# A change to a kernel

A Trainium2 kernel in Tile. Each change is traced through the code before it is run; then its result is given, and at the end why.

## The inputs

From the reference program:

~~~python
D_MODEL = 1024
BATCH = 1
SEQ = 256
DEPTH = 2
HEAD_DIM = 64
ATTN_HEADS = 8
ATTN_WIDTH = ATTN_HEADS * HEAD_DIM
GLA_HEADS = 4
GLA_DK = 64
GLA_DV = 128
GLA_K_WIDTH = GLA_HEADS * GLA_DK
GLA_V_WIDTH = GLA_HEADS * GLA_DV
GLA_GATE_RANK = 16
GLA_TAU = 16.0
GLA_CHUNK = 64
MIX_WIDTH = ATTN_WIDTH + GLA_V_WIDTH
IN_WIDTH = 3 * ATTN_WIDTH + 2 * GLA_K_WIDTH + 2 * GLA_V_WIDTH + GLA_GATE_RANK
D_FF = -(-8 * D_MODEL // (3 * 256)) * 256
ROPE_THETA = 500000.0
ROPE_DIM = HEAD_DIM // 4
DILATED_PATTERNS = ((128, 1), (512, 4), (2048, 16))
N_PATTERNS = len(DILATED_PATTERNS)
N_KEYS = DILATED_PATTERNS[0][0] // DILATED_PATTERNS[0][1] + 1
Q_BLOCK = 128
RMS_EPS = 1e-6
kernel_name = "hymba_dilated_gla_hybrid"
F32 = jnp.float32
_drawn_inputs = setup_inputs
def setup_inputs(seed: int = 0) -> dict:
    key = jax.random.key(seed)
    ks = jax.random.split(key, 16)
    L, D = DEPTH, D_MODEL
    def nrm(k, shape, fan_in):
        return jax.random.normal(k, shape, F32) * (fan_in ** -0.5)
    def gain(k, shape):
        return 1.0 + 0.05 * jax.random.normal(k, shape, F32)
    return {
        "x": jax.random.normal(ks[0], (BATCH, SEQ, D), F32),
        "mix_pre_norm": gain(ks[1], (L, D)),
        "mix_post_norm": gain(ks[2], (L, D)),
        "ffn_pre_norm": gain(ks[3], (L, D)),
        "ffn_post_norm": gain(ks[4], (L, D)),
        "w_in": nrm(ks[5], (L, D, IN_WIDTH), D),
        "gla_w_gate_up": nrm(ks[6], (L, GLA_GATE_RANK, GLA_K_WIDTH), GLA_GATE_RANK),
        "gla_b_gate": 0.1 * jax.random.normal(ks[7], (L, GLA_K_WIDTH), F32),
        "gla_out_norm": gain(ks[8], (L, GLA_V_WIDTH)),
        "attn_out_norm": gain(ks[9], (L, ATTN_WIDTH)),
        "w_out": nrm(ks[10], (L, MIX_WIDTH, D), MIX_WIDTH),
        "w_gate": nrm(ks[11], (L, D, D_FF), D),
        "w_up": nrm(ks[12], (L, D, D_FF), D),
        "w_down": nrm(ks[13], (L, D_FF, D), D_FF),
    }
def setup_inputs(seed=0):
    import zlib
    import numpy as np
    out = dict(_drawn_inputs(seed))
    spreads = {}
    factors = {}
    for name, (base, spread) in spreads.items():
        noise = np.random.default_rng([zlib.crc32(name.encode()), seed]).standard_normal(out[name].shape)
        drawn = base * np.exp(spread * noise) if base else spread * noise
        out[name] = __import__('jax').numpy.asarray(drawn.astype(out[name].dtype))
    for name, factor in factors.items():
        out[name] = (out[name] * factor).astype(out[name].dtype)
    return out
~~~

## The kernel

This version passes the check below.

~~~python
import math
from contextlib import ExitStack
import numpy as np
import concourse.bacc as bacc
import concourse.bass as bass
import concourse.tile as tile
from concourse import mybir
from concourse._compat import with_exitstack
from concourse.bass_utils import run_bass_kernel_spmd
from concourse.masks import make_identity
F32 = mybir.dt.float32
R32 = mybir.dt.float32r
I32 = mybir.dt.int32
AF = mybir.ActivationFunctionType
ALU = mybir.AluOpType
PSUM = bass.MemoryType.PSUM
P = 128
S = 256
D = 1024
L = 2
H = 8
HD = 64
AW = 512
GH = 4
GDK = 64
GDV = 128
RANK = 16
CH = 64
IN_W = 3088
DFF = 2816
ROPE = 16
TAU = 16.0
EPS = 1e-6
NEG = -1e30
LEVELS = (16, 8, 4, 2, 1)
FF_CHUNKS = (512, 512, 512, 512, 384, 384)
AHEAD = 6
LOAD_STEPS = 5
NW = 9
NRAW = 3
NWARM = 6
UNITS0 = [(n, j) for n in ("gqk", "aq", "ak", "gr", "gv", "av") for j in range(2)]
UNITS1 = [("gqk", 0), ("aq", 0), ("gqk", 1), ("aq", 1)] + UNITS0[4:]
DELAY = {
    "pre_tp": 1, "post_var": 2, "post_add": 1,
    "gla_tp": 1, "gla_z": 2, "gla_ls": 2, "gla_dve": 1, "gla_gram": 1,
    "go_mm": 1, "go_sq": 1, "go_var": 2, "go_r": 1, "go_tp": 1,
    "gate1": 2, "gate2": 1, "gate3": 1,
    "rope": 1, "rope_tp": 2, "score0": 1, "score_sm": 1, "prob_tp": 3, "group": 2,
    "ao_mm": 1, "ao_n": 1, "ao_sq": 1, "ao_var": 1, "ao_r": 1, "ao_tp": 1,
    "hid_tp": 2, "hid_tp_late": 17,
}
class Pacer:
    def __init__(self):
        self.now = 0
        self.tasks = []
        self.pumps = []
    def spawn(self, gen, delay=0):
        if delay > 0:
            self.tasks.append([self.now + delay, len(self.tasks), gen])
        else:
            self._advance(gen)
    def _advance(self, gen):
        for d in gen:
            if d > 0:
                self.tasks.append([self.now + d, len(self.tasks), gen])
                return
    def step(self):
        self.now += 1
        due = [t for t in self.tasks if t[0] <= self.now]
        self.tasks = [t for t in self.tasks if t[0] > self.now]
        for t in sorted(due, key=lambda t: (t[0], t[1])):
            self._advance(t[2])
        for p in self.pumps:
            p()
@with_exitstack
def trunk(ctx: ExitStack, tc: tile.TileContext, io: dict):
    nc = tc.nc
    const = ctx.enter_context(tc.tile_pool(name="const", bufs=1))
    wpool = ctx.enter_context(tc.tile_pool(name="wpool", bufs=NW))
    sb = ctx.enter_context(tc.tile_pool(name="sb", bufs=2))
    ps = ctx.enter_context(tc.tile_pool(name="ps", bufs=2, space=PSUM))
    ctx.enter_context(tc.manual_schedule())
    pace = Pacer()
    def bank(tag, name):
        return ps.tile([P, 512], F32, tag=tag, bufs={"mm": 2, "tp": 2, "ac": 4}[tag], name=name)
    def t2(name):
        return sb.tile([P, 512], F32, tag="t2", bufs=5, name=name)
    def small(name, n=1):
        return sb.tile([P, n], F32, tag="small", bufs=20, name=name)
    queue = []
    def add(key, srcs, rows, n):
        step = max(1, 1056 // n)
        for k0 in range(0, rows, step):
            queue.append((key, k0, min(step, rows - k0), n, srcs))
    for l in range(L):
        w_in, w_out = io["w_in"][l], io["w_out"][l]
        add((l, "gqk"), [w_in[:, 1536:2048], w_in[:, 3072:3088]], 8, 528)
        for name, c0 in (("aq", 0), ("ak", 512), ("gr", 2560), ("gv", 2048), ("av", 1024)):
            add((l, name), [w_in[:, c0:c0 + 512]], 8, 512)
        add((l, "wo_g"), [w_out[512:1024, :]], 4, 1024)
        add((l, "wo_a"), [w_out[0:512, :]], 4, 1024)
        f0 = 0
        for c, fw in enumerate(FF_CHUNKS):
            add((l, "gate", c), [io["w_gate"][l][:, f0:f0 + fw]], 8, fw)
            add((l, "up", c), [io["w_up"][l][:, f0:f0 + fw]], 8, fw)
            if c:
                add((l, "down", c - 1), [io["w_down"][l][f0 - FF_CHUNKS[c - 1]:f0, :]],
                    FF_CHUNKS[c - 1] // P, 1024)
            f0 += fw
        last = len(FF_CHUNKS) - 1
        add((l, "down", last), [io["w_down"][l][f0 - FF_CHUNKS[last]:f0, :]],
            FF_CHUNKS[last] // P, 1024)
    where = {}
    for i, q in enumerate(queue):
        where.setdefault(q[0], []).append(i)
    raws, parts, issued = [], [], []
    uses = [0] * len(queue)
    freed = [None] * len(queue)
    front = [0]
    def load_next():
        key, k0, kk, n, srcs = queue[len(raws)]
        raw = wpool.tile([P, kk, n], F32, tag="raw", bufs=NRAW, name="raw")
        c0 = 0
        for src in srcs:
            w = src.shape[1]
            nc.sync.dma_start(raw[:, :, c0:c0 + w],
                              src[k0 * P:(k0 + kk) * P, :].rearrange("(k p) n -> p k n", p=P))
            c0 += w
        raws.append(raw)
        issued.append(pace.now)
    def split_next():
        key, k0, kk, n, srcs = queue[len(parts)]
        raw = raws[len(parts)]
        hi = wpool.tile([P, kk, n], R32, tag="wh", name="wh")
        lo = wpool.tile([P, kk, n], R32, tag="wl", name="wl")
        nc.scalar.activation(hi, raw, AF.Copy)
        nc.vector.tensor_tensor(lo, raw, hi.bitcast(F32), op=ALU.subtract)
        parts.append((hi, lo))
    def can_split():
        i = len(parts)
        if i >= len(queue) or i >= len(raws):
            return False
        if pace.now - issued[i] < LOAD_STEPS:
            return False
        return i < NW or (freed[i - NW] is not None and freed[i - NW] < pace.now)
    def pump():
        if can_split() and len(parts) <= front[0] + AHEAD:
            split_next()
        while len(raws) < len(queue) and len(raws) < len(parts) + NRAW:
            load_next()
    def need(i):
        front[0] = max(front[0], i)
        while len(parts) <= i:
            if len(raws) <= i:
                load_next()
            split_next()
        return parts[i]
    def project(key, xt, outs, first=True, last=True, col_outer=False):
        idx = where[key]
        steps = []
        for i in idx:
            _, k0, kk, n, _ = queue[i]
            for k in range(kk):
                for o in range(len(outs)):
                    steps.append((o if col_outer else 0, i, k0, k, o))
        if col_outer:
            steps.sort()
        nk = sum(queue[i][2] for i in idx)
        cols, c = [], 0
        for o in outs:
            cols.append(slice(c, c + o.shape[-1]))
            c += o.shape[-1]
        left = {i: queue[i][2] * len(outs) for i in idx}
        for _, i, k0, k, o in steps:
            hi, lo = need(i)
            xh, xl = xt[k0 + k]
            w_h, w_l = hi[:, k, cols[o]], lo[:, k, cols[o]]
            f = first and k0 + k == 0
            e = last and k0 + k == nk - 1
            nc.tensor.matmul(outs[o], xh, w_h, start=f, stop=False)
            nc.tensor.matmul(outs[o], xh, w_l, start=False, stop=False)
            nc.tensor.matmul(outs[o], xl, w_h, start=False, stop=e)
            left[i] -= 1
            if left[i] == 0:
                uses[i] += 1
                if uses[i] == 2:
                    freed[i] = pace.now
            if outs[o].shape[-1] > 300 or o % 2:
                yield
    def gain(src, n, tag, bufs, eng=None):
        t = sb.tile([P, n], F32, tag=tag, bufs=bufs, name=tag)
        (eng or nc.sync).dma_start(t, bass.AP(tensor=src.tensor, offset=src.offset,
                                              ap=[[0, P], [1, n]]))
        return t
    gains = []
    for l in range(L):
        gains += [io["mix_pre_norm"][l], io["mix_post_norm"][l],
                  io["ffn_pre_norm"][l], io["ffn_post_norm"][l]]
    gtiles = {}
    def load_gain(i):
        if i < len(gains):
            gtiles[i] = gain(gains[i], D, "gain", 2)
    def rstd_of(parts_, n):
        v = small("var", n)
        if len(parts_) == 1:
            nc.vector.tensor_scalar(v, parts_[0], EPS, None, op0=ALU.add)
        else:
            nc.vector.scalar_tensor_tensor(v, parts_[0], EPS, parts_[1], op0=ALU.add, op1=ALU.add)
        r = small("rstd", n)
        nc.gpsimd.tensor_tensor(r, v, nhalf[:, :n], op=ALU.pow)
        return r
    def transpose_pe(src, t0, m, name):
        tp = bank("tp", f"tp_{name}")
        for i in range(m):
            nc.tensor.transpose(tp[:, i * P:(i + 1) * P],
                                src[:, (t0 + i) * P:(t0 + i + 1) * P], ident)
        return tp.rearrange("p (k t) -> p k t", t=P)[:, :m, :]
    def split_x(tv, m, j, name):
        hi = sb.tile([P, 4, P], R32, tag=f"xt{j}", bufs=6, name=f"xh_{name}")
        lo = sb.tile([P, 4, P], R32, tag=f"xt{j}", bufs=6, name=f"xl_{name}")
        nc.scalar.activation(hi[:, :m, :], tv, AF.Copy)
        nc.vector.tensor_tensor(lo[:, :m, :], tv, hi[:, :m, :].bitcast(F32), op=ALU.subtract)
        return [(hi[:, i, :], lo[:, i, :]) for i in range(m)]
    def pre_norm(j, gi, out):
        g = gtiles[gi]
        hx = sb.tile([P, D], F32, tag="wide", bufs=2, name="hx")
        xt = []
        tvs = []
        for i in range(2):
            c = slice(i * 512, (i + 1) * 512)
            nc.vector.tensor_tensor(hx[:, c], h[j][:, c], g[:, c], op=ALU.mult)
        for i in range(2):
            yield DELAY["pre_tp"] if i == 0 else 0
            tvs.append(transpose_pe(hx, 4 * i, 4, "x"))
            xt += split_x(tvs[i], 4, j, "x")
        if j == 1 and gi:
            load_gain(gi + 2)
        ms = small("ms")
        nc.scalar.activation(hx, h[j], AF.Square, scale=1.0 / 32.0, accum_out=ms)
        out[j] = (xt, rstd_of([ms], 1))
    def post_norm(j, banks, gi, then):
        g = gtiles[gi]
        ms, ts = [], []
        for i in range(2):
            t = t2("pn")
            junk = t2("sq")
            m = small("msh")
            nc.scalar.activation(junk, banks[i], AF.Square, scale=1.0 / 32.0, accum_out=m)
            nc.vector.tensor_tensor(t, banks[i], g[:, i * 512:(i + 1) * 512], op=ALU.mult)
            ms.append(m)
            ts.append(t)
        yield DELAY["post_var"]
        r = rstd_of(ms, 1)
        yield DELAY["post_add"]
        for i in range(2):
            c = slice(i * 512, (i + 1) * 512)
            nc.vector.scalar_tensor_tensor(h[j][:, c], ts[i], r, h[j][:, c],
                                           op0=ALU.mult, op1=ALU.add)
            if then is None:
                nc.sync.dma_start(io["out"][0, j * P:(j + 1) * P, c], h[j][:, c])
        if j == 1:
            load_gain(gi + 2)
        if then is not None:
            yield from then
    def mixer(l, xin, xout):
        gi = 4 * l
        st = [dict() for _ in range(2)]
        mixed = [[None] * 8 for _ in range(2)]
        gup = sb.tile([RANK + 1, 256], F32, tag="gup", bufs=1, name="gup")
        g_attn = g_gla = None
        def row_gains():
            nonlocal g_gla
            nc.sync.dma_start(gup[0:RANK, :], io["gla_w_gate_up"][l])
            nc.sync.dma_start(gup[RANK:RANK + 1, :], io["gla_b_gate"][l:l + 1, :])
            g_gla = gain(io["gla_out_norm"][l], AW, "ghead", 1)
        def attn_gain():
            nonlocal g_attn
            g_attn = gain(io["attn_out_norm"][l], AW, "ghead", 1)
        def copy_out(src, j, t):
            nc.scalar.activation(t, src, AF.Copy, scale=xin[j][1])
            return t
        def rows(hd):
            return slice((hd % 2) * GDK, (hd % 2 + 1) * GDK)
        def col(hd, t0):
            return (hd // 2) * P + t0
        def gla(j, qk):
            s = st[j]
            qks = sb.tile([P, 529], F32, tag="qks", bufs=1, name="qks")
            nc.gpsimd.memset(qks[:, 528:529], 1.0)
            for i in range(2):
                copy_out(qk[i][:, :264], j, qks[:, i * 264:(i + 1) * 264])
            yield DELAY["gla_tp"]
            ltp = bank("tp", "ltp")
            nc.tensor.transpose(ltp[0:RANK + 1, 0:P], qks[:, 512:529], ident)
            lowt = sb.tile([RANK + 1, P], F32, tag="lowt", bufs=2, name="lowt")
            nc.vector.tensor_copy(lowt, ltp[0:RANK + 1, 0:P])
            tp = bank("tp", "tp_gqk")
            for i, c in enumerate((2, 3, 0, 1)):
                nc.tensor.transpose(tp[:, i * P:(i + 1) * P], qks[:, c * P:(c + 1) * P], ident)
            kq = sb.tile([P, 512], F32, tag="kq", bufs=2, name="kq")
            nc.vector.tensor_copy(kq[:, 0:256], tp[:, 0:256])
            nc.scalar.activation(kq[:, 256:512], tp[:, 256:512], AF.Copy, scale=GDK ** -0.5)
            yield DELAY["gla_z"]
            zb = bank("tp", "z")
            for p in range(2):
                nc.tensor.matmul(zb[:, p * P:(p + 1) * P], gup[:, p * P:(p + 1) * P], lowt,
                                 start=True, stop=True)
            z = zb[:, 0:256]
            e = sb.tile([P, 256], F32, tag="lsig", bufs=1, name="lsig")
            nc.scalar.activation(e, z, AF.Abs)
            nc.scalar.activation(e, e, AF.Exp, scale=-1.0)
            nc.scalar.activation(e, e, AF.Ln, bias=1.0)
            yield DELAY["gla_ls"]
            nc.vector.scalar_tensor_tensor(e, z, 0.0, e, op0=ALU.min, op1=ALU.subtract)
            b = sb.tile([P, 256], F32, tag="decay", bufs=1, name="decay")
            nc.vector.tensor_tensor_scan(b, scanm, e, 0.0, op0=ALU.mult, op1=ALU.add)
            b3 = b.rearrange("p (a t) -> p a t", t=P)
            exs = [sb.tile([P, 4, 256], F32, tag="wide", bufs=2, name=f"ex{i}") for i in range(2)]
            def ex(i):
                return exs[i // 4][:, i % 4, :]
            order = (32,) + LEVELS
            for i, ll in enumerate(order):
                bv = b.rearrange("p (n w l) -> p n w l", w=2, l=ll)
                ev = ex(i).rearrange("p (n w l) -> p n w l", w=2, l=ll)
                n = 256 // (2 * ll)
                ref = bv[:, :, 0, ll - 1:ll].to_broadcast([P, n, ll])
                nc.vector.tensor_tensor(ev[:, :, 0, :], ref, bv[:, :, 0, :], op=ALU.subtract)
                nc.vector.tensor_tensor(ev[:, :, 1, :], bv[:, :, 1, :], ref, op=ALU.subtract)
                if i % 2:
                    yield DELAY["gla_dve"]
                if i == 3:
                    nc.scalar.activation(exs[0], exs[0], AF.Exp, scale=1.0 / TAU)
            e64 = ex(6).rearrange("p (a t) -> p a t", t=P)
            bl0 = b3[:, :, CH - 1:CH]
            bl1 = b3[:, :, P - 1:P]
            nc.vector.tensor_tensor(e64[:, :, 0:CH], bl0.to_broadcast([P, 2, CH]),
                                    b3[:, :, 0:CH], op=ALU.subtract)
            nc.vector.tensor_copy(e64[:, :, CH:P], b3[:, :, CH:P])
            xa = ex(7).rearrange("p (a t) -> p a t", t=P)
            if j == 0:
                nc.vector.tensor_tensor(xa[:, :, 0:CH], e64[:, :, 0:CH],
                                        bl1.to_broadcast([P, 2, CH]), op=ALU.add)
                nc.vector.tensor_tensor(xa[:, :, CH:P], bl1.to_broadcast([P, 2, CH]),
                                        b3[:, :, CH:P], op=ALU.subtract)
            else:
                nc.vector.tensor_copy(xa[:, :, 0:CH], b3[:, :, 0:CH])
                nc.vector.tensor_tensor(xa[:, :, CH:P], b3[:, :, CH:P],
                                        bl0.to_broadcast([P, 2, CH]), op=ALU.add)
            nc.scalar.activation(exs[1], exs[1], AF.Exp, scale=1.0 / TAU)
            yield DELAY["gla_dve"]
            for i, ll in enumerate(order + (64,)):
                n = 256 // (2 * ll)
                mixv = bass.AP(tensor=kq.tensor, offset=kq.offset,
                               ap=[kq.ap[0], [2 * ll, n], [256 + ll, 2], [1, ll]])
                ev = ex(i).rearrange("p (n w l) -> p n w l", w=2, l=ll)
                nc.vector.tensor_tensor(ev, ev, mixv, op=ALU.mult)
                if i % 2:
                    yield DELAY["gla_dve"]
            half = kq[:, 0:256] if j == 0 else kq[:, 256:512]
            cross = sb.tile([P, 256], F32, tag=f"cross{j}", bufs=1, name=f"cross{j}")
            nc.vector.tensor_tensor(cross, half, ex(7), op=ALU.mult)
            s["cross"] = cross
            yield DELAY["gla_gram"]
            nlev = len(LEVELS) + 1
            fine = [bank("ac", f"fine{r}") for r in range(2)]
            for i in range(nlev):
                for hd in range(GH):
                    r = rows(hd)
                    o0 = i * 64 + (hd // 2) * 32
                    for g in range(4):
                        cc = col(hd, 32 * g)
                        if i < len(LEVELS):
                            lt = ex(1 + i)[r, cc:cc + 32]
                            rt = lt
                        else:
                            lt = kq[r, cc:cc + 32]
                            rt = kq[r, 256 + cc:256 + cc + 32]
                        nc.tensor.matmul(fine[hd % 2][32 * g:32 * g + 32, o0:o0 + 32],
                                         lt, rt, start=True, stop=True)
            coarse = [bank("ac", f"coarse{r}") for r in range(2)]
            for hd in range(GH):
                r = rows(hd)
                cc = col(hd, 0)
                dst = coarse[hd % 2]
                p = hd // 2
                nc.tensor.matmul(dst[0:64, p * 64:(p + 1) * 64], ex(6)[r, cc:cc + 64],
                                 ex(6)[r, cc + 64:cc + 128], start=True, stop=True)
                for g in range(2):
                    nc.tensor.matmul(dst[64 * g:64 * g + 32, 128 + p * 32:160 + p * 32],
                                     ex(0)[r, cc + 64 * g:cc + 64 * g + 32],
                                     ex(0)[r, cc + 64 * g + 32:cc + 64 * g + 64],
                                     start=True, stop=True)
                if j == 1:
                    nc.tensor.matmul(dst[:, 256 + p * P:256 + (p + 1) * P],
                                     st[0]["cross"][r, cc:cc + P], cross[r, cc:cc + P],
                                     start=True, stop=True)
            pt = gla_pt[j].rearrange("p (b a) t -> p a b t", a=2)
            dg = sb.tile([P, 2, 2, 32], F32, tag="dg", bufs=1, name="dg")
            nc.gpsimd.memset(dg, 0.0)
            if j == 1:
                s["pab"] = sb.tile([P, GH, P], F32, tag="pab", bufs=1, name="pab")
                pab = s["pab"].rearrange("p (b a) t -> p a b t", a=2)
            for r in range(2):
                for i in range(nlev):
                    nc.vector.copy_predicated(
                        dg[:, r, :, :], gmask[:, i:i + 1, :].to_broadcast([P, 2, 32]),
                        fine[r][:, i * 64:(i + 1) * 64].rearrange("p (b t) -> p b t", t=32))
                yield DELAY["gla_dve"]
                nc.scalar.activation(pt[0:64, r, :, 64:128],
                                     coarse[r][0:64, 0:128].rearrange("p (b t) -> p b t", t=64),
                                     AF.Copy)
                for g in range(2):
                    q = slice(64 * g, 64 * g + 32)
                    nc.scalar.activation(
                        pt[q, r, :, 64 * g + 32:64 * g + 64],
                        coarse[r][q, 128:192].rearrange("p (b t) -> p b t", t=32), AF.Copy)
                if j == 1:
                    nc.scalar.activation(
                        pab[:, r, :, :],
                        coarse[r][:, 256:512].rearrange("p (b t) -> p b t", t=P), AF.Copy)
            yield DELAY["gla_dve"]
            for g in range(4):
                q = slice(32 * g, 32 * g + 32)
                nc.scalar.activation(pt[q, :, :, q], dg[q, :, :, :], AF.Copy)
        def gla_out(j, gv):
            s = st[j]
            t = sb.tile([P, 512], F32, tag="gv", bufs=2, name="gv")
            s["gv"] = copy_out(gv, j, t)
            yield DELAY["go_mm"]
            ob = bank("ac", "gla_o")
            for hd in range(GH):
                c = slice(hd * GDV, (hd + 1) * GDV)
                if j == 1:
                    nc.tensor.matmul(ob[:, c], s["pab"][:, hd, :], st[0]["gv"][:, c],
                                     start=True, stop=False)
                nc.tensor.matmul(ob[:, c], gla_pt[j][:, hd, :], s["gv"][:, c],
                                 start=(j == 0), stop=True)
            yield DELAY["go_sq"]
            sq = t2("gsq")
            ms = small("gms", GH)
            for hd in range(GH):
                c = slice(hd * GDV, (hd + 1) * GDV)
                nc.scalar.activation(sq[:, c], ob[:, c], AF.Square, scale=GDV ** -0.5,
                                     accum_out=ms[:, hd:hd + 1])
            on = t2("gon")
            nc.vector.tensor_tensor(on, ob, s["gate"], op=ALU.mult)
            yield DELAY["go_var"]
            r = rstd_of([ms], GH)
            yield DELAY["go_r"]
            nc.vector.tensor_tensor(on.rearrange("p (a t) -> p a t", t=GDV),
                                    on.rearrange("p (a t) -> p a t", t=GDV),
                                    r[:, :, None].to_broadcast([P, GH, GDV]), op=ALU.mult)
            yield DELAY["go_tp"]
            mixed[j][4:8] = split_x(transpose_pe(on, 0, 4, "g"), 4, j, "g")
        def gate_of(j, gr):
            x = copy_out(gr, j, t2("grs"))
            e = sb.tile([P, 512], F32, tag="gate", bufs=2, name="gate")
            st[j]["gate"] = e
            nc.scalar.activation(e, x, AF.Abs)
            nc.scalar.activation(e, e, AF.Exp, scale=-1.0)
            nc.scalar.activation(e, e, AF.Ln, bias=1.0)
            yield DELAY["gate1"]
            nc.vector.scalar_tensor_tensor(e, x, 0.0, e, op0=ALU.min, op1=ALU.subtract)
            nc.vector.tensor_tensor(x, x, g_gla, op=ALU.mult)
            if j == 1:
                attn_gain()
            yield DELAY["gate2"]
            nc.scalar.activation(e, e, AF.Exp)
            yield DELAY["gate3"]
            nc.vector.tensor_tensor(e, e, x, op=ALU.mult)
        kt = sb.tile([P, 4, 2 * P], F32, tag="kt", bufs=1, name="kt")
        def roped_t(j, src, dst):
            t = copy_out(src, j, t2("qk_sb"))
            v = t.rearrange("p (a d) -> p a d", d=HD)
            cs = rope[:, j, 0:1, :].to_broadcast([P, H, ROPE])
            sn0 = rope[:, j, 1:2, 0:8].to_broadcast([P, H, 8])
            sn1 = rope[:, j, 1:2, 8:16].to_broadcast([P, H, 8])
            a = sb.tile([P, H, ROPE], F32, tag="ra", bufs=1, name="ra")
            c = sb.tile([P, H, ROPE], F32, tag="rc", bufs=1, name="rc")
            yield DELAY["rope"]
            nc.vector.tensor_tensor(a, v[:, :, 0:ROPE], cs, op=ALU.mult)
            nc.vector.tensor_tensor(c[:, :, 0:8], v[:, :, 8:16], sn0, op=ALU.mult)
            nc.vector.tensor_tensor(c[:, :, 8:16], v[:, :, 0:8], sn1, op=ALU.mult)
            nc.vector.tensor_tensor(v[:, :, 0:ROPE], a, c, op=ALU.add)
            yield DELAY["rope_tp"]
            tv = transpose_pe(t, 0, 4, "heads")
            nc.scalar.activation(dst, tv, AF.Copy)
        def attn_q(j, src):
            qt = sb.tile([P, 4, P], F32, tag="qt", bufs=2, name="qt")
            st[j]["qt"] = qt
            yield from roped_t(j, src, qt)
        def attn_k(j, src):
            s = st[j]
            yield from roped_t(j, src, kt[:, :, j * P:(j + 1) * P])
            yield DELAY["score0"]
            nk = P * (j + 1)
            per = 512 // nk
            lc = logc[:, 0, :] if j == 0 else logc[:, 1:3, :].rearrange("p a t -> p (a t)")
            nm = small("nmax", H)
            rs = small("rsum", H)
            s["rs"] = rs
            s["pts"] = {}
            groups = [[q + r for q in range(0, H, 2)][i:i + per]
                      for i in range(0, H // 2, per) for r in range(2)]
            def one_group(gi, heads):
                sc = bank("ac", "score")
                for i, hd in enumerate(heads):
                    r = slice((hd % 2) * HD, (hd % 2 + 1) * HD)
                    nc.tensor.matmul(sc[:, i * nk:(i + 1) * nk], s["qt"][r, hd // 2, :],
                                     kt[r, hd // 2, 0:nk], start=True, stop=True)
                pr = sb.tile([P, 512], F32, tag="prob", bufs=2, name="prob")
                yield DELAY["score_sm"]
                for i, hd in enumerate(heads):
                    c = slice(i * nk, (i + 1) * nk)
                    one = slice(hd, hd + 1)
                    nc.vector.tensor_tensor_reduce(pr[:, c], sc[:, c], lc, -HD ** -0.5, -4.0 * NEG,
                                                   ALU.add, ALU.min, nm[:, one])
                    nc.scalar.activation(pr[:, c], pr[:, c], AF.Exp, bias=nm[:, one], scale=-1.0,
                                         accum_out=rs[:, one])
                yield DELAY["prob_tp"]
                tp = bank("tp", "tp_prob")
                for i in range(4):
                    nc.tensor.transpose(tp[:, i * P:(i + 1) * P], pr[:, i * P:(i + 1) * P], ident)
                pt = sb.tile([P, 512], F32, tag="ptile", bufs=6, name="ptile")
                if gi % 2:
                    nc.vector.tensor_copy(pt, tp)
                else:
                    nc.scalar.activation(pt, tp, AF.Copy)
                for i, hd in enumerate(heads):
                    s["pts"][hd] = (pt, i * (j + 1))
            for gi, heads in enumerate(groups):
                pace.spawn(one_group(gi, heads))
                yield DELAY["group"]
        def attn_v(j, src):
            s = st[j]
            t = sb.tile([P, 512], F32, tag="av", bufs=2, name="av")
            s["av"] = copy_out(src, j, t)
            yield DELAY["ao_mm"]
            ob = bank("ac", "att_o")
            nb = j + 1
            for hd in range(H):
                pt, i = s["pts"][hd]
                c = slice(hd * HD, (hd + 1) * HD)
                for m in range(nb):
                    nc.tensor.matmul(ob[:, c], pt[:, (i + m) * P:(i + m + 1) * P],
                                     st[m]["av"][:, c], start=(m == 0), stop=(m == nb - 1))
            ri = small("rinv", H)
            nc.vector.reciprocal(ri, s["rs"])
            yield DELAY["ao_n"]
            on = t2("aon")
            nc.vector.tensor_tensor(on.rearrange("p (a t) -> p a t", t=HD),
                                    ob.rearrange("p (a t) -> p a t", t=HD),
                                    ri[:, :, None].to_broadcast([P, H, HD]), op=ALU.mult)
            yield DELAY["ao_sq"]
            sq = t2("asq")
            ms = small("ams")
            nc.scalar.activation(sq, on, AF.Square, scale=AW ** -0.5, accum_out=ms)
            yield DELAY["ao_var"]
            r = rstd_of([ms], 1)
            yield DELAY["ao_r"]
            nc.vector.scalar_tensor_tensor(on, on, r, g_attn, op0=ALU.mult, op1=ALU.mult)
            yield DELAY["ao_tp"]
            mixed[j][0:4] = split_x(transpose_pe(on, 0, 4, "a"), 4, j, "a")
        task = {"gqk": gla, "aq": attn_q, "ak": attn_k, "gr": gate_of, "gv": gla_out, "av": attn_v}
        def unit(name, j):
            while xin[j] is None:
                yield
            if name == "gqk":
                outs = [bank("mm", "gqk0"), bank("ac", "gqk1")]
                yield from project((l, name), xin[j][0], [o[:, :264] for o in outs])
                pace.spawn(gla(j, outs))
            else:
                pb = bank("mm", name)
                yield from project((l, name), xin[j][0], [pb])
                pace.spawn(task[name](j, pb))
        nc.scalar.preload_act_table_set("natural_log_exp_and_others")
        order = UNITS0 if l == 0 else UNITS1
        for n, (name, j) in enumerate(order):
            if n == 1:
                row_gains()
            yield from unit(name, j)
        for j in range(2):
            bk = [bank("ac", f"wo{i}") for i in range(2)]
            for part, lo in (("wo_g", 4), ("wo_a", 0)):
                while mixed[j][lo] is None:
                    yield
                yield from project((l, part), mixed[j][lo:lo + 4], bk, first=(lo == 4),
                                   last=(lo == 0))
            pace.spawn(post_norm(j, bk, gi + 1, pre_norm(j, gi + 2, xout)))
    def ffn(l, xin, xout):
        gi = 4 * l + 3
        nch = len(FF_CHUNKS)
        acc = [None, None]
        hid = {}
        nc.scalar.preload_act_table(AF.Silu)
        sgs = {}
        def gate(c, j):
            while xin[j] is None:
                yield
            fw = FF_CHUNKS[c]
            gb = bank("mm", "gate_ps")
            yield from project((l, "gate", c), xin[j][0], [gb[:, :fw]])
            sgs[j] = t2("sg")
            nc.scalar.activation(sgs[j][:, :fw], gb[:, :fw], AF.Silu, scale=xin[j][1])
        def up(c, j):
            fw = FF_CHUNKS[c]
            ub = bank("mm", "up_ps")
            yield from project((l, "up", c), xin[j][0], [ub[:, :fw]])
            pace.spawn(hidden(c, j, ub[:, :fw], sgs[j]))
        def hidden(c, j, ub, sg):
            m = FF_CHUNKS[c] // P
            nc.vector.scalar_tensor_tensor(sg[:, :m * P], ub, xin[j][1], sg[:, :m * P],
                                           op0=ALU.mult, op1=ALU.mult)
            yield DELAY["hid_tp"] if c in (0, nch - 1) else DELAY["hid_tp_late"]
            hid[c, j] = split_x(transpose_pe(sg, 0, m, "h"), m, j, "h")
        def down(c, j):
            if acc[j] is None:
                acc[j] = [bank("ac", f"dn{j}{i}") for i in range(2)]
            while (c, j) not in hid:
                yield
            yield from project((l, "down", c), hid[c, j], acc[j], first=(c == 0),
                               last=(c == nch - 1), col_outer=(c == nch - 1))
        for c in range(nch):
            if c == 0:
                seq = [(gate, 0), (up, 0), (gate, 1), (up, 1)]
            else:
                seq = [(gate, 0), (gate, 1), (up, 0), (up, 1)]
            for part, j in seq:
                yield from part(c, j)
            if 0 < c < nch - 1:
                for j in range(2):
                    yield from down(c - 1, j)
        for j in range(2):
            yield from down(nch - 2, j)
            yield from down(nch - 1, j)
            then = pre_norm(j, gi + 1, xout) if l + 1 < L else None
            pace.spawn(post_norm(j, acc[j], gi, then))
    warm = t2("warm")
    nc.vector.memset(warm, 0.0)
    nhalf = const.tile([P, 4], F32, name="nhalf")
    ident = const.tile([P, P], F32, name="ident")
    make_identity(nc, ident)
    nc.gpsimd.memset(nhalf, -0.5)
    h = [const.tile([P, D], F32, name=f"h{j}") for j in range(2)]
    for i in range(2):
        c = slice(i * 512, (i + 1) * 512)
        nc.sync.dma_start(h[0][:, c], io["x"][0, 0:P, c])
    gtiles[0] = gain(gains[0], D, "gain", 2)
    load_next()
    nc.sync.dma_start(h[1], io["x"][0, P:2 * P, :])
    load_next()
    load_next()
    logc = const.tile([P, 3, P], F32, name="logc")
    rope = const.tile([P, 2, 2, ROPE], F32, name="rope")
    scanm = const.tile([P, 2 * P], F32, name="scanm")
    gmask = const.tile([P, len(LEVELS) + 1, 32], I32, name="gmask")
    gla_pt = []
    for j in range(2):
        t = const.tile([P, GH, P], F32, name=f"gla_pt{j}")
        nc.gpsimd.memset(t, 0.0)
        gla_pt.append(t)
    wps = bank("ac", "warm")
    for _ in range(NWARM):
        nc.tensor.matmul(wps, warm[:, :P], warm, start=True, stop=True)
    xt = [None, None]
    pace.pumps.append(pump)
    pace.spawn(pre_norm(0, 0, xt))
    pace.step()
    for _ in range(2):
        split_next()
        load_next()
    pace.spawn(pre_norm(1, 0, xt))
    def consts():
        for t, name in ((rope, "rope"), (scanm, "scanm"), (logc, "logc"), (gmask, "gmask")):
            nc.sync.dma_start(t, io[name])
        yield 8
        load_gain(1)
        load_gain(2)
    pace.spawn(consts(), 4)
    def main():
        x = xt
        for l in range(L):
            xf = [None, None]
            yield from mixer(l, x, xf)
            x = [None, None]
            yield from ffn(l, xf, x)
    for _ in main():
        pace.step()
    while pace.tasks:
        pace.step()
def tables():
    t = np.arange(S)
    dist = t[:, None] - t[None, :]
    mult = ((dist >= 0) & (dist <= 128)).astype(np.float64)
    mult += (dist >= 0) & (dist % 4 == 0) & (dist <= 512)
    mult += (dist >= 0) & (dist % 16 == 0) & (dist <= 2048)
    lc = np.where(mult > 0, 8.0 * np.log(np.maximum(mult, 1.0)), NEG).astype(np.float32)
    logc = np.stack([lc[:P, :P], lc[P:, :P], lc[P:, P:]], axis=1)
    half = ROPE // 2
    inv = np.float32(500000.0) ** (-(np.arange(half, dtype=np.float32) * np.float32(2.0))
                                   / np.float32(ROPE))
    ang = t.astype(np.float32)[:, None] * inv.astype(np.float32)[None, :]
    cos, sin = np.cos(ang), np.sin(ang)
    rope = np.stack([np.concatenate([cos, cos], 1), np.concatenate([-sin, sin], 1)], axis=1)
    rope = rope.reshape(2, P, 2, ROPE).transpose(1, 0, 2, 3).astype(np.float32)
    scanm = np.ones((P, 2 * P), np.float32)
    scanm[:, ::CH] = 0.0
    s = np.arange(32)[:, None]
    u = np.arange(32)[None, :]
    ms = [(s // (2 * ll) == u // (2 * ll)) & (s % (2 * ll) < ll) & (u % (2 * ll) >= ll)
          for ll in LEVELS] + [s == u]
    gmask = np.tile(np.stack(ms, axis=1), (4, 1, 1)).astype(np.int32)
    return {"logc": logc, "rope": rope, "scanm": scanm, "gmask": gmask}
def kernel(**inputs):
    arrays = {k: np.ascontiguousarray(np.asarray(v)) for k, v in inputs.items()}
    arrays.update({k: np.ascontiguousarray(v) for k, v in tables().items()})
    nc = bacc.Bacc("TRN2", target_bir_lowering=False, num_devices=1)
    io = {}
    for k, v in arrays.items():
        io[k] = nc.dram_tensor(k, v.shape, mybir.dt.from_np(v.dtype), kind="ExternalInput").ap()
    io["out"] = nc.dram_tensor("out_0_dram", arrays["x"].shape, F32, kind="ExternalOutput").ap()
    with tile.TileContext(nc) as tc:
        trunk(tc, io)
    if not nc.is_finalized():
        nc.finalize()
    r = run_bass_kernel_spmd(nc, [arrays], core_ids=[0])
    return r.results[0]["out_0_dram"]
~~~

## The check

Each version is built for the chip and then run in the instruction-level simulator with its race detector on. The run must end, and the outputs must be finite and agree with the reference within bounds. A version can fail by a data race, a semaphore race, a deadlock, NaN or inf, wrong values, a read of memory that it has not written, or a refusal by the build. The simulator fills memory that was never written with NaN and refuses most reads of bytes that still belong to an earlier tile. Tile gives a tile its slot at its first write; tiles of one tag take their slots in the order in which the code first writes them, while other ready work may be reordered; a deadlock over slots is found when the kernel is built. The race detector takes semaphore waits and drains, with what follows from them, as order. Queue order serves between TensorE's matmuls and transposes, except in the row-tile case below; on another engine it does not order a compute instruction's write after an earlier compute instruction's read, whatever the distance. It also counts as data races, when nothing orders them, two engines on one PSUM bank and 32-partition quadrant, reads included; two matmuls from different row tiles of one tiling mode into one bank and quadrant; and two Pool instructions in which different Q7 cores both read or both write the same 16 partitions, the cores being counted from each operand's start partition. A wait on an engine's compute instruction covers its earlier compute instructions. Most reads of SBUF or PSUM bytes last written under another tensor's name are refused, padding included.

## Change 1, to the kernel above

~~~diff
--- before.py
+++ after.py
@@ -1,4 +1,4 @@
-import math
+import itertools
 from contextlib import ExitStack
 import numpy as np
 import concourse.bacc as bacc
@@ -39,10 +39,10 @@
 NW = 9
 NRAW = 3
 NWARM = 6
-UNITS0 = [(n, j) for n in ("gqk", "aq", "ak", "gr", "gv", "av") for j in range(2)]
-UNITS1 = [("gqk", 0), ("aq", 0), ("gqk", 1), ("aq", 1)] + UNITS0[4:]
+UNITS0 = [(n, j) for n in ("aq", "ak", "gr", "gv", "av") for j in range(2)]
+UNITS1 = [("gqk", 0), ("aq", 0), ("gqk", 1), ("aq", 1)] + UNITS0[2:]
 DELAY = {
-    "pre_tp": 1, "post_var": 2, "post_add": 1,
+    "pre_tp": 1, "pre_sq": 3, "gla_b": 12, "post_var": 2, "post_add": 1,
     "gla_tp": 1, "gla_z": 2, "gla_ls": 2, "gla_dve": 1, "gla_gram": 1,
     "go_mm": 1, "go_sq": 1, "go_var": 2, "go_r": 1, "go_tp": 1,
     "gate1": 2, "gate2": 1, "gate3": 1,
@@ -80,7 +80,7 @@
     wpool = ctx.enter_context(tc.tile_pool(name="wpool", bufs=NW))
     sb = ctx.enter_context(tc.tile_pool(name="sb", bufs=2))
     ps = ctx.enter_context(tc.tile_pool(name="ps", bufs=2, space=PSUM))
-    ctx.enter_context(tc.manual_schedule())
+    ctx.enter_context(tc.manual_schedule(engines={nc.tensor.engine, nc.sync.engine, nc.scalar.engine, nc.gpsimd.engine}))
     pace = Pacer()
     def bank(tag, name):
         return ps.tile([P, 512], F32, tag=tag, bufs={"mm": 2, "tp": 2, "ac": 4}[tag], name=name)
@@ -234,11 +234,14 @@
             yield DELAY["pre_tp"] if i == 0 else 0
             tvs.append(transpose_pe(hx, 4 * i, 4, "x"))
             xt += split_x(tvs[i], 4, j, "x")
+        rs = out[2]
+        out[j] = xt
         if j == 1 and gi:
             load_gain(gi + 2)
+        yield DELAY["pre_sq"]
         ms = small("ms")
         nc.scalar.activation(hx, h[j], AF.Square, scale=1.0 / 32.0, accum_out=ms)
-        out[j] = (xt, rstd_of([ms], 1))
+        rs[j] = rstd_of([ms], 1)
     def post_norm(j, banks, gi, then):
         g = gtiles[gi]
         ms, ts = [], []
@@ -278,7 +281,7 @@
             nonlocal g_attn
             g_attn = gain(io["attn_out_norm"][l], AW, "ghead", 1)
         def copy_out(src, j, t):
-            nc.scalar.activation(t, src, AF.Copy, scale=xin[j][1])
+            nc.scalar.activation(t, src, AF.Copy, scale=xin[2][j])
             return t
         def rows(hd):
             return slice((hd % 2) * GDK, (hd % 2 + 1) * GDK)
@@ -563,21 +566,40 @@
             yield DELAY["ao_tp"]
             mixed[j][0:4] = split_x(transpose_pe(on, 0, 4, "a"), 4, j, "a")
         task = {"gqk": gla, "aq": attn_q, "ak": attn_k, "gr": gate_of, "gv": gla_out, "av": attn_v}
+        def first_pair():
+            outs = [[bank("mm", "gqk0"), bank("ac", "gqk1")] for _ in range(2)]
+            runs = {}
+            for part in range(4):
+                for j in range(2):
+                    while xin[j] is None:
+                        yield
+                    if j not in runs:
+                        runs[j] = project((l, "gqk"), xin[j], [o[:, :264] for o in outs[j]])
+                    yield from itertools.islice(runs[j], 2)
+                if part == 2:
+                    row_gains()
+            for j in range(2):
+                for _ in runs[j]:
+                    pass
+                pace.spawn(gla(j, outs[j]), j * DELAY["gla_b"])
         def unit(name, j):
             while xin[j] is None:
                 yield
             if name == "gqk":
                 outs = [bank("mm", "gqk0"), bank("ac", "gqk1")]
-                yield from project((l, name), xin[j][0], [o[:, :264] for o in outs])
+                yield from project((l, name), xin[j], [o[:, :264] for o in outs])
                 pace.spawn(gla(j, outs))
             else:
                 pb = bank("mm", name)
-                yield from project((l, name), xin[j][0], [pb])
+                yield from project((l, name), xin[j], [pb])
                 pace.spawn(task[name](j, pb))
-        nc.scalar.preload_act_table_set("natural_log_exp_and_others")
+        if l:
+            nc.scalar.preload_act_table_set("natural_log_exp_and_others")
+        if l == 0:
+            yield from first_pair()
         order = UNITS0 if l == 0 else UNITS1
         for n, (name, j) in enumerate(order):
-            if n == 1:
+            if l and n == 0:
                 row_gains()
             yield from unit(name, j)
         for j in range(2):
@@ -600,17 +622,17 @@
                 yield
             fw = FF_CHUNKS[c]
             gb = bank("mm", "gate_ps")
-            yield from project((l, "gate", c), xin[j][0], [gb[:, :fw]])
+            yield from project((l, "gate", c), xin[j], [gb[:, :fw]])
             sgs[j] = t2("sg")
-            nc.scalar.activation(sgs[j][:, :fw], gb[:, :fw], AF.Silu, scale=xin[j][1])
+            nc.scalar.activation(sgs[j][:, :fw], gb[:, :fw], AF.Silu, scale=xin[2][j])
         def up(c, j):
             fw = FF_CHUNKS[c]
             ub = bank("mm", "up_ps")
-            yield from project((l, "up", c), xin[j][0], [ub[:, :fw]])
+            yield from project((l, "up", c), xin[j], [ub[:, :fw]])
             pace.spawn(hidden(c, j, ub[:, :fw], sgs[j]))
         def hidden(c, j, ub, sg):
             m = FF_CHUNKS[c] // P
-            nc.vector.scalar_tensor_tensor(sg[:, :m * P], ub, xin[j][1], sg[:, :m * P],
+            nc.vector.scalar_tensor_tensor(sg[:, :m * P], ub, xin[2][j], sg[:, :m * P],
                                            op0=ALU.mult, op1=ALU.mult)
             yield DELAY["hid_tp"] if c in (0, nch - 1) else DELAY["hid_tp_late"]
             hid[c, j] = split_x(transpose_pe(sg, 0, m, "h"), m, j, "h")
@@ -636,20 +658,24 @@
             yield from down(nch - 1, j)
             then = pre_norm(j, gi + 1, xout) if l + 1 < L else None
             pace.spawn(post_norm(j, acc[j], gi, then))
+    nc.scalar.preload_act_table_set("natural_log_exp_and_others")
     warm = t2("warm")
     nc.vector.memset(warm, 0.0)
     nhalf = const.tile([P, 4], F32, name="nhalf")
     ident = const.tile([P, P], F32, name="ident")
     make_identity(nc, ident)
     nc.gpsimd.memset(nhalf, -0.5)
+    ones = const.tile([1, P], F32, name="ones")
+    nc.vector.memset(ones, 1.0)
+    grow = sb.tile([1, D], F32, tag="wide", bufs=2, name="grow")
     h = [const.tile([P, D], F32, name=f"h{j}") for j in range(2)]
+    nc.sync.dma_start(grow, gains[0].rearrange("(a n) -> a n", a=1))
     for i in range(2):
         c = slice(i * 512, (i + 1) * 512)
         nc.sync.dma_start(h[0][:, c], io["x"][0, 0:P, c])
-    gtiles[0] = gain(gains[0], D, "gain", 2)
+    load_next()
     load_next()
     nc.sync.dma_start(h[1], io["x"][0, P:2 * P, :])
-    load_next()
     load_next()
     logc = const.tile([P, 3, P], F32, name="logc")
     rope = const.tile([P, 2, 2, ROPE], F32, name="rope")
@@ -663,13 +689,20 @@
     wps = bank("ac", "warm")
     for _ in range(NWARM):
         nc.tensor.matmul(wps, warm[:, :P], warm, start=True, stop=True)
-    xt = [None, None]
+    gtiles[0] = sb.tile([P, D], F32, tag="gain", bufs=2, name="gain")
+    for i in range(2):
+        c = slice(i * 512, (i + 1) * 512)
+        gb = bank("tp", "gain_ps")
+        nc.tensor.matmul(gb, ones, grow[:, c], start=True, stop=True)
+        nc.scalar.activation(gtiles[0][:, c], gb, AF.Copy)
+    xt = [None, None, {}]
     pace.pumps.append(pump)
     pace.spawn(pre_norm(0, 0, xt))
+    split_next()
+    load_next()
     pace.step()
-    for _ in range(2):
-        split_next()
-        load_next()
+    split_next()
+    load_next()
     pace.spawn(pre_norm(1, 0, xt))
     def consts():
         for t, name in ((rope, "rope"), (scanm, "scanm"), (logc, "logc"), (gmask, "gmask")):
@@ -681,9 +714,9 @@
     def main():
         x = xt
         for l in range(L):
-            xf = [None, None]
+            xf = [None, None, {}]
             yield from mixer(l, x, xf)
-            x = [None, None]
+            x = [None, None, {}]
             yield from ffn(l, xf, x)
     for _ in main():
         pace.step()
~~~

### Trace

1. Hunks in order.
- Import `itertools` in place of `math`.
- `UNITS0` loses gqk. `UNITS0[2:]` is ak, gr, gv, av, the same tail as the old `[4:]`. New delays `pre_sq` 3 and `gla_b` 12.
- `manual_schedule` names tensor, sync, scalar and gpsimd; vector is left out.
- `pre_norm`: `out[j] = xt` is published early; `rs[j]` is set 3 steps later; `hx` (tag "wide") lives longer.
- Readers use `xin[2][j]` and `xin[j]`.
- `first_pair`: two "mm" and two "ac" banks open together; `row_gains()` at part 2.
- The table preload moves; `row_gains` is at `l and n == 0`.
- New `ones` [1,128], `grow` [1,1024] on "wide", `gain_ps` on "tp"; `gtiles[0]` is written by ScalarE.
- The startup order of `load_next` and `split_next` changes.

2. `row_gains` for l=1: is `gup` rewritten too early, or under a wrong name? It runs before `unit("gqk", 0)`. `gup` and `g_gla` are then written before `gla` and `gate_of` read them. "gup" (bufs=1) waits for layer 0's `zb` matmuls, and "ghead" (bufs=1) waits for layer 0's `g_attn` read in `attn_v`. Both were issued a whole ffn earlier and depend on nothing later in the sync queue. For l=0 the call at part 2 comes before either `gla` spawn.

3. Gain broadcast. `matmul(gb, ones, grow[:, c])` has K=1, M=128, N=512, fp32 operands at partition 0 in SBUF, one bank out. Each has `start=True` and its own "tp" tile. `ones` is written by the memset, `grow` whole by its DMA. Both halves of `gtiles[0]` are written by the Copy. The product is 1.0 × g. `grow` takes wide slot 0 and is released after the two matmuls, which need only the DMA and the memset. SBUF grows by 512 B for `ones`; the total is not formed here.

4. Startup loads ("raw", bufs=3). gqk: step = 1056//528 = 2, so parts 0..3 with kk=2. Three loads, then `split_next` (part 0) and load 3 into raw 0's slot. `pace.step()` sets now=1; the pump refuses because 1−0 < 5. Then split 1 and load 4. Each load follows the split that frees its slot. The counts match the old code (parts 2, raws 5).

5. Is `xin[2][j]` set before it is read in Python? A missing key would stop the build.
- Layer 0: pre_norm(0) sets `xt[0]` at now=1 and `rs[0]` at 4. pre_norm(1) spawns at 1, sets `xt[1]` at 2 and `rs[1]` at 5. With 264 ≤ 300, `project` yields only for odd `o`: 8 yields per j, and islice 2×4 = 8 consumes all of them. j=0 runs two k (now 1→3), j=1 two (→5), and so on up to now=17. `gla(0)` reads at 17.
- ffn `gate`/`up`: `project` yields 8 times before the `xin[2][j]` read, and 8 > 3.
- Layer 1 gqk and aq: 8 yields as well. No key is missing.

6. first_pair accumulation. outs[0] and outs[1] are four distinct tiles: mm 2 of 2, ac 2 plus the finished `wps`. Each group starts with `f` at k=0 in its own bank, so no `start` clears another group's bits. The drain `for _ in runs[j]` issues no matmul. `uses[i]` reaches 2 inside j=1's run, since `left[i]` is counted before the yield.

7. "mm" slots after first_pair. `gla(0)` copies out at 17. aq0 takes gqk0(0)'s slot. aq1 starts at 25 and needs gqk0(1)'s slot, freed by `gla(1)`'s `copy_out`, which is issued at 17+12 = 29. PE therefore stalls at aq1's first matmul until that ScalarE copy runs. Does anything ahead of it on ScalarE need PE work queued after 25?

8. Timeline for steps 25–29.
- gla(0): 17 copy; 18 transposes; 20 z matmuls and Abs/Exp/Ln; 22 scan, levels 0–1; 23 levels 2–3; 24 exp(exs[0]), levels 4–5; 25 exp(exs[1]); 26, 27, 28 mults; 29 last mult and `cross`; 30 fine matmuls.
- In `unit`, aq0's eighth yield moves now to 25; then `attn_q(0)` spawns with `copy_out` and yields 1.
- 26: rope vector ops, then `yield DELAY["rope_tp"]` = 2.
- 28: `tv = transpose_pe(t, 0, 4, "heads")` on PE, then `nc.scalar.activation(dst, tv, AF.Copy)` on ScalarE.
- 29: `gla(1)` issues the `qks` memset and `copy_out(qk[0]...)` on ScalarE.

aq1's matmuls are issued from now=25, so the first of them precede the step-28 transposes in the PE stream.

9. Checking the slot count. `bank("mm", ...)` has bufs 2. First writes in order: gqk0(0), gqk0(1), aq0, aq1. aq0 waits for gqk0(0)'s release at its step-17 copy, which comes in time. When aq1 needs a slot, the two live tiles are gqk0(1) and aq0. aq0's only reader is `copy_out` at now=25, issued before aq1's first matmul. Step 7 assumed strict rotation. The pool allocates from free slots, so aq1 can take aq0's slot once that copy completes. That copy depends on aq0's matmuls, on `rs[0]` set at 4, and on earlier ScalarE work. Step 7 is corrected: with free-pool allocation there is no stall on gla(1). Under strict rotation the cycle would be: aq1 matmul → copy at 29 → ScalarE copy at 28 → PE transpose at 28 → aq1 matmul. The allocator's lines are not printed. ak0 starts at 33, after gla(1)'s copy at 29.

10. Two gla runs 12 steps apart on narrow tags.
- "wide" (bufs=2): gla(0)'s exs are read until the matmuls at 30. gla(1) first writes its exs at 29+1+2+2 = 34. Both hx tiles ended at 4 and 5.
- "qks", "lsig", "decay": gla(0)'s readers end at 18, 22 and 25.
- "kq" has bufs=2.
- "dg": gla(0) memsets at 30 and reads last at 33; gla(1) memsets at 42.
- "ac": gqk1(1) is freed at 29. fine and coarse of gla(0) take 4 banks at 30, released by 31. gla(1) takes 4 at 42, released by 43. ak0 ends at 41; rope at 42, transposes at 44, first score at 45. No overlap beyond 4.
- "tp": 28 heads, 30 ltp and tp_gqk, 32 z (read until 34), 36 heads. At most two are live.

11. Later `pre_norm` calls. `hx` lives 3 more steps. In layer 1, gqk0 projects for 8 steps and the exs come 5 later. hx(1) may overlap, since ffn's down(·,1) runs 24 steps after j=0's norm. The main loop reaches layer 1 only after post_norm(1) spawns at T. hx(1) is written at T+3 and Square is issued at T+7; gla(0)'s exs are first written at T+13. "gain": `load_gain(gi+2)` still follows the reads of g. The Square write over `hx` is tracked against the transposes by Tile. Freeing the vector engine leaves dependency tracking in place; the builder's handling of `engines=` is not printed. The scan is one instruction, with no state across instructions.

12. Weighing. No certain fault follows from the printed lines. The riskiest new access is aq1's first matmul into an "mm" slot while gqk0(1) is held until 29. It is closed by `t = copy_out(src, j, t2("qk_sb"))` issued at 25, which frees aq0's bank. A deadlock remains possible under rotating slots, and a refusal of the `engines=` argument is a smaller risk. The forecast is a pass.

Verdict before the run: it passes the check (chance of passing: 66 in 100).

### Result

The version passed the check.

## Why change 1 passed

A near version read memory that it had not written, or went out of bounds:

~~~text
RuntimeError: Attempt to read data for sbuf tensor gup_156 (id: 35) accessed memory that's uninitialized
~~~

From that version to this one:

~~~diff
--- before.py
+++ after.py
@@ -577,4 +577,6 @@
                         runs[j] = project((l, "gqk"), xin[j], [o[:, :264] for o in outs[j]])
                     yield from itertools.islice(runs[j], 2)
+                if part == 2:
+                    row_gains()
             for j in range(2):
                 for _ in runs[j]:
@@ -598,5 +600,5 @@
         order = UNITS0 if l == 0 else UNITS1
         for n, (name, j) in enumerate(order):
-            if n == 1:
+            if l and n == 0:
                 row_gains()
             yield from unit(name, j)
~~~

The exposed place is the order in which `gup` is written and read in layer 0. `row_gains()` holds the only two DMAs into `gup`, and `gla` reads it in `nc.tensor.matmul(zb[...], gup[:, p * P:(p + 1) * P], lowt, ...)`. The rule comes from the code and the message: Tile draws a read's dependency on a write only if that write is already traced, so the DMAs must be issued before that matmul.

`first_pair` ends at step 17 and spawns `gla(0)`. After `gla_tp` 1 and `gla_z` 2, the `zb` matmuls are issued at step 20. The line `if part == 2: row_gains()` issues the DMAs at step 13, seven steps earlier.

The near version kept `if n == 1`. In the old kernel that index fell right after `unit("gqk", 0)`, three steps before the read. With gqk removed from `UNITS0`, `n == 1` comes after `unit("aq", 0)`, whose 8 yields end at step 25. The matmul at 20 then reads `gup` with no earlier write, which matches "gup_156 ... uninitialized"; the message names the tensor only, and that matmul line is the only reader of `gup` in the code. For layer 1, `if l and n == 0` loads before `unit("gqk", 0)`. Behaviour on a chip: not run.

The trace in hindsight. Step 2 decided it: the call at part 2 "comes before either `gla` spawn" (13 against 17 and 29).

Step 7 was false: aq1 "needs gqk0(1)'s slot"; aq0's bank is free after the copy at 25, as step 9 corrected.

Step 10, "released by 31" and "released by 43": for r=1 the `fine` reads come at 31 and 43, the `coarse` copies at 32 and 44, still before the first score at 45.

Step 11, "24 steps", was false: the last two chunks are 384 wide, so each `down` has 3 rows × 2 banks = 6 yields, and the pair for j=1 runs 12 steps. The times T+3, T+7 and T+13 stand.

Steps 9 and 11 rested on lines not printed (slot choice, `engines=`). The pass settles both for this build: no slot deadlock on "mm", no refusal. Step 12 ranked the "mm" slot riskiest; the near version points to `gup`.

To carry over. When a change removes or reorders entries of a unit list, recount every load that is keyed on a loop index (`if n == 1`) in pacer steps, and confirm it is still issued before the first reader in a spawned task.
